# A change to a kernel

A Trainium2 kernel in raw Bass. Each change is traced through the code before it is run; then its result is given, and at the end why.

## The inputs

From the reference program:

~~~python
D_MODEL = 1024
BATCH = 1
SEQ = 512
DEPTH = 1
DEC_BATCH = 8
DEC_SEQ = 4
PAST_LEN = 1024
PAGE_SIZE = 128
HEAD_DIM = 64
CONV_CH = D_MODEL // 4
WINDOWS = (128, 512, 2048)
DILATIONS = (1, 4, 16)
N_DIL_GROUPS = len(WINDOWS)
HEADS_PER_GROUP = (D_MODEL - CONV_CH) // (N_DIL_GROUPS * HEAD_DIM)
N_ATTN_HEADS = N_DIL_GROUPS * HEADS_PER_GROUP
ATTN_WIDTH = N_ATTN_HEADS * HEAD_DIM
N_STEPS = WINDOWS[0] // DILATIONS[0]
N_KEYS = N_STEPS + 1
BLK = 128
CONV_K = 3
N_BUCKETS = 32
MAX_DISTANCE = WINDOWS[-1]
N_EXPERTS = 64
TOP_K = 8
N_ROUTE_GROUPS = 8
TOPK_GROUPS = 4
D_EXPERT = D_MODEL // 4
ROUTED_SCALE = 2.5
MOE_CHUNK = 512
RMS_EPS = 1e-6
N_PROJ = 3 * ATTN_WIDTH + 3 * CONV_CH
kernel_name = 'hymba_dilated_swa_shortconv_moe_step'
~~~

The reference program's inputs, by name, type and shape:

~~~text
x_prompt: float32 [1, 512, 1024]
x_sample: float32 [8, 4, 1024]
c_prompt: float32 [1, 1024]
c_sample: float32 [8, 1024]
cache_k_w128: float32 [1, 8, 128, 4, 64]
cache_v_w128: float32 [1, 8, 128, 4, 64]
cache_k_w512: float32 [1, 8, 512, 4, 64]
cache_v_w512: float32 [1, 8, 512, 4, 64]
cache_k_w2048: float32 [1, 8, 1024, 4, 64]
cache_v_w2048: float32 [1, 8, 1024, 4, 64]
state_conv: float32 [1, 8, 2, 256]
rel_bias: float32 [32, 12]
norm1_g: float32 [1, 1024]
norm2_g: float32 [1, 1024]
w_ada: float32 [1, 1024, 6144]
b_ada: float32 [1, 6144]
w_in: float32 [1, 1024, 3072]
q_norm_g: float32 [1, 64]
k_norm_g: float32 [1, 64]
conv_w: float32 [1, 3, 256]
w_o: float32 [1, 1024, 1024]
w_router: float32 [1, 1024, 64]
b_router: float32 [1, 64]
w_gate_e: float32 [1, 64, 1024, 256]
w_up_e: float32 [1, 64, 1024, 256]
w_down_e: float32 [1, 64, 256, 1024]
w_gate_s: float32 [1, 1024, 256]
w_up_s: float32 [1, 1024, 256]
w_down_s: float32 [1, 256, 1024]
~~~

## The kernel

This version passes the check below. Parts that the changes do not touch are left out, as marked.

~~~python
from contextlib import ExitStack
import numpy as np
import concourse.bass as bass
from concourse import mybir
F32 = mybir.dt.float32
BF16 = mybir.dt.bfloat16
I32 = mybir.dt.int32
ALU = mybir.AluOpType
ACT = mybir.ActivationFunctionType
AX = mybir.AxisListType.X
P = 128
D = 1024
KD = D // P
SEQ = 512
DIL = 4
PT_ = SEQ // DIL
B = 8
T = 4
NS = B * T
NTOK = SEQ + NS
TILES = 5
SAMPLE = 4
ORDER = [4, 0, 1, 2, 3]
G = 3
H = 4
DH = 64
GW = H * DH
AW = G * GW
CC = 256
NE = 64
FE = 256
NPROJ = 3 * AW + 3 * CC
WB = (128, 512, 1024)
DILS = (1, 4, 16)
STEPS = 128
NEG = -1.0e30
EPS = 1e-6
SEC = 6 * D
ADA_W = 256
ADA_N = SEC // ADA_W
ADA_1 = 2 * D // ADA_W
# ... lines 42 to 47 stand in the diff
KEYS = (128, 128, 64)
SEG = tuple(k + NS for k in KEYS)
SOFF = (0, SEG[0], SEG[0] + SEG[1])
SW = sum(SEG)
# ... lines 52 to 55 left out
def bucket(dist):
    if dist < 16:
        return dist
    large = 16 + int(np.float32(np.log(np.float32(dist) / np.float32(16))) / np.float32(np.log(2048 / 16))
                     * np.float32(16))
    return min(large, 31)
# ... lines 62 to 68 stand in the diff
def constants():
    c = np.zeros((P, CSTW), np.float32)
    def put(name, a):
        o, w = CST[name]
        c[:, o:o + w] = a
# ... lines 74 to 96 left out
    put("slot", s)
    put("tri8", np.broadcast_to((np.arange(8)[None, :] < np.arange(8)[:, None]).reshape(-1), (P, 64)))
# ... lines 99 to 104 stand in the diff
            x = 127 - y
            if v < 7:
# ... lines 107 to 149 left out
def ring_items():
    items = [("ada", i) for i in range(ADA_1)]
# ... lines 152 to 155 left out
def build(nc, a, out):
    (y_p, y_s, kp0, vp0, kp1, vp1, kp2, vp2, conv_p, ks0, vs0, ks1, vs1, ks2, vs2, conv_s) = out
    k_prompt, v_prompt, k_sample, v_sample = (kp0, kp1, kp2), (vp0, vp1, vp2), (ks0, ks1, ks2), (vs0, vs1, vs2)
    k_cache = (a["cache_k_w128"], a["cache_k_w512"], a["cache_k_w2048"])
    v_cache = (a["cache_v_w128"], a["cache_v_w512"], a["cache_v_w2048"])
    mods_d = nc.dram_tensor("mods_d", [1 + B, SEC], F32, kind="Internal").ap()
    new_d = nc.dram_tensor("new_d", [3, NS, AW], F32, kind="Internal").ap()
    bias_d = nc.dram_tensor("bias_d", [G * H, NVEC * VL], F32, kind="Internal").ap()
# ... lines 164 to 172 left out
    with ExitStack() as ctx:
        mem = ctx.enter_context(nc.sbuf_tensor("mem", [P, 53100], F32))
# ... lines 175 to 179 left out
        def at(off, *dims, parts=P):
            n = int(np.prod(dims))
            v = mem[0:parts, off:off + n]
            if len(dims) == 2:
                v = v.rearrange("p (a b) -> p a b", a=dims[0])
            elif len(dims) == 3:
                v = v.rearrange("p (a b c) -> p a b c", a=dims[0], b=dims[1])
            return v
        def tensor(*dims, parts=P):
            return at(take(int(np.prod(dims))), *dims, parts=parts)
        def sem(name):
            return ctx.enter_context(nc.semaphore(name))
        m_ring = take(RING * SLOT)
        m_hT = take(KD * NTOK)
        m_qk = take(2 * 6 * NTOK)
        m_vr = take(TILES * AW)
        m_kn = take(5 * PJ_W)
        m_mod = take(4 * D)
        m_smp = take(7 * D)
        m_att = take(3072)
        m_cv = take(3204)
        ring = [at(m_ring + SLOT * i, SLOT) for i in range(RING)]
# ... lines 202 to 209 left out
        sq = [at(m_kn + PJ_W * (3 + i), PJ_W) for i in range(2)]
        wt = [at(m_kn + PJ_W * i, PJ_W) for i in range(2)]
        m1 = [[at(m_mod + D * (2 * s + i), D) for i in range(2)] for s in range(2)]
# ... lines 213 to 222 stand in the diff
        crow = at(m_att, D, parts=1 + B)
# ... lines 224 to 230 stand in the diff
        gT = at(m_cv + 2 * (2 + SEQ) + 2 * NTOK, 2, NTOK)
        cst = tensor(CSTW)
        def const(name, parts=P, w=None):
# ... lines 234 to 242 stand in the diff
        gk = tensor(DH)
        rows19 = at(m_vr + P, CC, parts=19)
# ... lines 245 to 251 stand in the diff
        sp = tensor(SW)
        spT = at(m_kn + 2 * PJ_W, 2 * G, P)
        wr = at(m_smp + 6 * D, KD, NE)
# ... lines 255 to 291 left out
        pb = [ctx.enter_context(nc.psum_tensor(f"pb{i}", [P, 512], F32)) for i in range(8)]
        s_cst, s_oh, s_in, s_x = sem("s_cst"), sem("s_oh"), sem("s_in"), sem("s_x")
        s_ring = [sem(f"s_ring{i}") for i in range(RING)]
# ... lines 295 to 301 stand in the diff
        s_h, s_hTp, s_hT = sem("s_h"), sem("s_hTp"), sem("s_hT")
        s_pj, s_sq, s_var, s_sd, s_pjq, s_kn, s_pjv, s_cmul = (sem(n) for n in (
            "s_pj", "s_sq", "s_var", "s_sd", "s_pjq", "s_kn", "s_pjv", "s_cmul"))
        s_qkp, s_qk = sem("s_qkp"), sem("s_qk")
# ... lines 306 to 313 stand in the diff
        s_tb = [sem(f"s_tb{i}") for i in range(2)]
        s_S, s_add, s_mx, s_ex, s_P, s_Tp, s_T, s_O, s_Oe = (sem(n) for n in (
            "s_S", "s_add", "s_mx", "s_ex", "s_P", "s_Tp", "s_T", "s_O", "s_Oe"))
        s_wo, s_wg, s_x1 = sem("s_wo"), sem("s_wg"), sem("s_x1")
        s_caches, s_newrows = sem("s_caches"), sem("s_newrows")
        s_ss2, s_var2, s_sd2, s_h2, s_h2p, s_h2T = (sem(n) for n in (
            "s_ss2", "s_var2", "s_sd2", "s_h2", "s_h2p", "s_h2T"))
        s_h2w = [sem(f"s_h2w{i}") for i in range(2)]
        s_yw = [sem(f"s_yw{i}") for i in range(2)]
        s_lg, s_rz, s_sc, s_su, s_sg, s_hs, s_sd_, s_ysh, s_M, s_G, s_gw, s_rank, s_ecol, s_eT, s_meta = (
            sem(n) for n in ("s_lg", "s_rz", "s_sc", "s_su", "s_sg", "s_hs", "s_sd_", "s_ysh", "s_M", "s_G", "s_gw",
                             "s_rank", "s_ecol", "s_eT", "s_meta"))
        s_zero, s_zw, s_g2 = sem("s_zero"), sem("s_zw"), sem("s_g2")
        s_oneh, s_im, s_ix, s_tp, s_xa, s_xd, s_gc, s_upg, s_up, s_si, s_he, s_dn, s_ya, s_yd, s_ixs, s_sca = (
            sem(n) for n in ("s_oneh", "s_im", "s_ix", "s_tp", "s_xa", "s_xd", "s_gc", "s_upg", "s_up", "s_si", "s_he",
                             "s_dn", "s_ya", "s_yd", "s_ixs", "s_sca"))
        s_ga = [sem(f"s_ga{i}") for i in range(ET)]
        s_wgu = [sem(f"s_wgu{i}") for i in range(ET)]
        s_wdn = [sem(f"s_wdn{i}") for i in range(ET)]
# ... lines 333 to 338 stand in the diff
            return slice(P * j, P * j + (NS if j == SAMPLE else P))
        def nt(j):
            return NS if j == SAMPLE else P
# ... lines 342 to 345 left out
        @block.sync
        def _(eng):
# ... lines 348 to 363 stand in the diff
                        eng.wait_ge(s_wo, 5 * (i0 + 1))
                slot = ring[n % RING]
# ... lines 366 to 371 stand in the diff
                elif kind == "wo":
                    dst = slot[:, 0:KD * WO_W[i]].rearrange("p (k n) -> p k n", k=KD)
                    src = w_o[:, :, sum(WO_W[:i]):sum(WO_W[:i + 1])]
                elif kind == "sdown":
                    dst = slot[:, 0:2 * D].rearrange("p (k n) -> p k n", k=2)
                    src = a["w_down_s"].rearrange("z (k p) n -> p (z k) n", p=P)
                else:
                    dst = slot[:, 0:KD * FE].rearrange("p (k n) -> p k n", k=KD)
                    src = a["w_gate_s" if kind == "sgate" else "w_up_s"].rearrange("z (k p) n -> p (z k) n", p=P)
                eng.dma_start(dst, src).then_inc(s_ring[n % RING], 16)
                if n == 2:
                    for r in range(DIL):
                        eng.dma_start(x_t[:, r, :], xp[r]).then_inc(s_x, 16)
                    eng.dma_start(x_t[0:NS, SAMPLE, :], xs).then_inc(s_x, 16)
            eng.wait_ge(s_pjv, 10)
            for r in range(DIL):
                for g in range(G):
                    skip = max(0, SEQ - WB[g]) // DIL
# ... lines 390 to 402 stand in the diff
            for kv, dsts in ((1, k_sample), (2, v_sample)):
                for g in range(G):
                    eng.dma_start(dsts[g][0, :, WB[g] - T:, :, :].rearrange("b t h d -> b t (h d)"),
# ... lines 406 to 436 left out
            for s in range(ET):
                eng.wait_ge(s_wgu[s], 32 * (groups + 1))
# ... lines 439 to 445 stand in the diff
        def _(eng):
            eng.memset(relb[:], 1.0).then_inc(s_ones, 1)
            eng.dma_start(ohp[:], a["k_ohp"]).then_inc(s_oh, 16)
            eng.dma_start(ohs[:], a["k_ohs"]).then_inc(s_oh, 16)
            eng.dma_start(sel[:], a["k_sel"].rearrange("q (g t p) -> q g t p", g=G, t=T)).then_inc(s_oh, 16)
            eng.wait_ge(s_ones, 1)
            eng.dma_start(relb[0:32, :], a["rel_bias"]).then_inc(s_oh, 16)
            eng.dma_start(gq[:], a["q_norm_g"].to_broadcast([P, DH])).then_inc(s_small, 16)
            eng.dma_start(gk[:], a["k_norm_g"].to_broadcast([P, DH])).then_inc(s_small, 16)
            eng.dma_start(br[:], a["b_router"].to_broadcast([P, NE])).then_inc(s_small, 16)
            eng.wait_ge(s_bev, 5)
            eng.dma_start(bias_d, bv[:]).then_inc(s_bvw, 16)
            def mod_out(i):
                eng.wait_ge(s_mrow, i + 1)
                eng.dma_start(mods_d[:, ADA_W * i:ADA_W * (i + 1)], mrow[:, i % 4, :]).then_inc(s_modw[i % 4], 16)
# ... lines 461 to 492 stand in the diff
            for i in range(ADA_N - 4, ADA_N):
                mod_out(i)
            eng.wait_ge(s_bvw, 16)
            eng.wait_ge(s_h, TILES)
            def bias_table(h):
                for g, v0, nv in ((0, 0, 7), (1, 7, 1), (2, 8, 1)):
                    src = bass.AP(tensor=bias_d.tensor, offset=((g * H + h) * NVEC + v0) * VL,
                                  ap=[[1, P], [VL, nv], [1, P]])
                    eng.dma_start(tb[h % 2][:, v0:v0 + nv, :], src).then_inc(s_tb[h % 2], 16)
            bias_table(0)
# ... lines 503 to 525 stand in the diff
                        eng.dma_start(dst, src).then_inc(s_m2, 16)
            eng.dma_start(wr[:], a["w_router"].rearrange("z (k p) e -> p (z k) e", p=P)).then_inc(s_wr, 16)
# ... lines 528 to 557 left out
            with eng.Fori(0, groups) as i:
                for s in range(ET):
# ... lines 560 to 569 left out
                    eng.indirect_dma_start(out=y_d, out_offset=bass.IndirectOffsetOnAxis(ap=ixs[s][:, 0:1], axis=0),
                                           in_=yo[s][:], in_offset=None, compute_op=ALU.add).then_inc(s_sca, 16)
            eng.wait_ge(s_sca, 16 * ET * groups + 16)
            for s in range(ET):
                eng.wait_ge(s_ga[s], 16 * (groups + 1))
# ... lines 575 to 601 stand in the diff
                if j:
                    eng.wait_ge(s_ss1, j)
                eng.activation(junk[0:nt(j), :], x_t[0:nt(j), j, :], ACT.Square,
                               accum_out=ss1[0:nt(j), j:j + 1]).then_inc(s_ss1, 1)
# ... lines 606 to 612 stand in the diff
                    n = nt(tt)
                    eng.activation(hT[:, 4 * half:4 * half + 4, tok(tt)],
                                   pb[2 + half][:, 0:4 * n].rearrange("p (k n) -> p k n", k=4),
                                   ACT.Copy).then_inc(s_hT, 1)
            def qk_out(z):
# ... lines 618 to 620 left out
                dst = (qT, kT)[c // 2][:, 3 * (c % 2):3 * (c % 2) + 3, tok(tt)]
# ... lines 622 to 626 left out
                elif c >= 2:
                    for g, lo, hi in KSEG[c % 2]:
                        skip = max(0, SEQ - WB[g]) // DIL
                        base = PJ_W * (c % 2) - GW * g
                        dst = k_prompt[g].rearrange("z y (l r) h d -> (z y r) l (h d)", r=DIL)[tt]
                        eng.dma_start(dst[:, base + lo:base + hi], kn[z % 3][skip:P, lo:hi]
                                      ).then_inc(s_kout[z % 3], 16)
            for c in range(8):
                for j, tt in enumerate(ORDER if c < 6 else range(3)):
# ... lines 636 to 644 left out
                    elif z < 30:
                        eng.wait_ge(s_pj, z + 1)
                        eng.activation(v_r[0:n, tt, PJ_W * (c - 4):PJ_W * (c - 3)], pb[z % 2][0:n, 0:PJ_W],
                                       ACT.Copy).then_inc(s_pjv, 1)
                    elif z < 34:
                        eng.wait_ge(s_pj, z + 1)
                        dst = (uT, gT)[(z - 30) // 2][:, z % 2, :]
# ... lines 652 to 660 stand in the diff
                               pb[6 + o][0:NS, 0:2 * NS * G].rearrange("p (g e n) -> p g e n", g=G, e=2),
                               ACT.Copy).then_inc(s_snT, 1)
            eng.wait_ge(s_csT, 1)
            eng.activation(cso[:], pb[5][0:18, 0:CC], ACT.Copy).then_inc(s_cso, 1)
            eng.wait_ge(s_cso, 1)
            eng.dma_start(conv_p.rearrange("z y j c -> (z y j) c"), cso[0:2, :]).then_inc(s_cout, 16)
            eng.dma_start(conv_s.rearrange("z b j c -> (z b j) c"), cso[2:18, :]).then_inc(s_cout, 16)
            eng.wait_ge(s_smx, 1)
            eng.activation(sp[:], sp[:], ACT.Exp, bias=snm, accum_out=szs).then_inc(s_sex, 1)
            for u in range(18):
# ... lines 671 to 675 left out
                if u >= 2:
# ... lines 677 to 679 left out
                    eng.activation(catT[hb:hb + DH, 0:6, P * r:P * (r + 1)].rearrange("p (g e) n -> p e g n", e=2)[:, h // 2],
                                   pb[6][hb:hb + DH, 0:G * P].rearrange("p (g n) -> p g n", g=G),
                                   ACT.Copy).then_inc(s_Oe, 1)
                if u == 4:
                    eng.wait_ge(s_sPTp, 1)
                    eng.activation(spT[:, 0:2, :], pb[7][:, 0:256].rearrange("p (a b) -> p a b", a=2), ACT.Copy)
                    eng.activation(spT[0:64, 2, :], pb[7][0:64, 256:384], ACT.Copy).then_inc(s_sPT, 1)
                if u == 6:
                    eng.wait_ge(s_sPTp, 2)
                    eng.activation(spT[0:NS, 3:6, :], pb[7][0:NS, 0:384].rearrange("p (a b) -> p a b", a=3),
                                   ACT.Copy).then_inc(s_sPT, 1)
                if 1 <= u <= 16:
                    i = (u - 1) % 2
                    eng.wait_ge(s_Tp, 2 * u - 1)
                    if u >= 3:
                        eng.wait_ge(s_O, u - 2)
                    eng.activation(pT_t[i][:, 0:512], pb[4][:, :], ACT.Copy).then_inc(s_T, 1)
                    eng.wait_ge(s_Tp, 2 * u)
                    eng.activation(pT_t[i][:, 512:768], pb[5][:, 0:256], ACT.Copy).then_inc(s_T, 1)
            eng.wait_ge(s_spv, G * B)
            for hh in range(2):
                o = pb[7][DH * hh:DH * (hh + 1), 0:384].rearrange("p (q s n) -> p s q n", q=6, s=2)[:, hh]
                eng.activation(catT[DH * hh:DH * (hh + 1), 0:6, SEQ:NTOK], o, ACT.Copy).then_inc(s_sO, 1)
# ... lines 703 to 748 left out
            with eng.Fori(0, groups) as i:
                for s in range(ET):
# ... lines 751 to 756 left out
                    eng.wait_ge(s_dn, 2 * ET + 2 * t + 1)
                    eng.wait_ge(s_gc, t + 1)
                    eng.wait_ge(s_ixs, t + 1)
                    eng.activation(yo[s][:, 0:512], pb[2][:, :], ACT.Copy, scale=gcol[s]).then_inc(s_ya, 1)
            eng.wait_ge(s_cout, 32)
        @block.tensor
        def _(eng):
            ident, flip = const("ident"), const("flip")
# ... lines 765 to 779 stand in the diff
                    eng.wait_ge(s_bev, q - 3)
# ... lines 781 to 784 left out
                else:
                    mm = eng.matmul(pb[q % 4][0:G * H, 0:SW], lhsT=relb[0:32, :], rhs=ohs[:, SW * (q - 5):SW * (q - 4)],
# ... lines 787 to 824 stand in the diff
                for k in range(KD):
# ... lines 826 to 830 left out
            def qk_turn(z):
# ... lines 832 to 836 left out
                for m in range(3):
                    to, rows = pb[2 + z % 2][:, n * m:n * (m + 1)], kn[z % 3][0:n, P * m:P * (m + 1)]
                    if z < 10 and tt != SAMPLE:
                        last = eng.matmul(to, lhsT=rows, rhs=flip, start=True, stop=True)
                    else:
                        last = turn(to, rows, n)
                last.then_inc(s_qkp, 1)
            eng.wait_ge(s_hT, 2 * TILES)
            for c in range(8):
# ... lines 846 to 848 left out
                for j, tt in enumerate(ORDER if c < 6 else range(3)):
# ... lines 850 to 866 left out
                    if z == 29:
# ... lines 868 to 875 stand in the diff
                    hb, q = DH * (h % 2), 2 * g + h // 2
                    c0 = 2 * NS * g + NS * (h // 2)
                    mm = eng.matmul(pb[6 + h % 2][0:NS, c0:c0 + NS], lhsT=kT[hb:hb + DH, q, SEQ:NTOK],
# ... lines 879 to 881 left out
            eng.wait_ge(s_mrow, ADA_N)
            turn(pb[5][0:18, 0:P], csx[:, 0, :], P)
            turn(pb[5][0:18, P:CC], csx[:, 1, :], P).then_inc(s_csT, 1)
            eng.wait_ge(s_sco, G * B)
            eng.wait_ge(s_snT, 2)
            for g in range(G):
                turn(pb[7][:, SOFF[g]:SOFF[g] + KEYS[g]], st[0:KEYS[g], g, :], KEYS[g])
                last = turn(pb[7][:, SOFF[g] + KEYS[g]:SOFF[g] + SEG[g]], stn[:, g, :], NS)
# ... lines 890 to 892 left out
            for u in range(18):
# ... lines 894 to 919 left out
                if u == 4:
                    eng.wait_ge(s_sP, 1)
                    for g in range(G):
                        last = turn(pb[7][0:KEYS[g], P * g:P * (g + 1)], sp[:, SOFF[g]:SOFF[g] + KEYS[g]], P)
                    last.then_inc(s_sPTp, 1)
                if u == 6:
                    eng.wait_ge(s_sPT, 1)
                    for g in range(G):
                        last = turn(pb[7][0:NS, P * g:P * (g + 1)], sp[:, SOFF[g] + KEYS[g]:SOFF[g] + SEG[g]], P)
# ... lines 929 to 938 left out
                if u == 8:
                    eng.wait_ge(s_sPT, 2)
                    for g in range(G):
                        for hp in range(2):
                            q = 2 * g + hp
                            eng.matmul(pb[7][:, 64 * q:64 * (q + 1)], lhsT=v_r[0:NS, SAMPLE, P * q:P * (q + 1)],
                                       rhs=spT[0:NS, 3 + g, 64 * hp:64 * (hp + 1)], start=(q == 0), stop=False,
                                       skip_group_check=True)
                if 8 <= u < 16:
# ... lines 948 to 966 stand in the diff
            eng.wait_ge(s_Oe, 16)
# ... lines 968 to 1097 left out
        def _(eng):
            links = [0]
            def link(ins):
                links[0] += 1
                ins.then_inc(s_link, 1)
                eng.wait_ge(s_link, links[0])
            link(eng.memset(ss1, 1.0))
            link(eng.memset(ss2, 1.0))
# ... lines 1106 to 1144 stand in the diff
                                              in1=m1[s][0][0:n, :], op0=ALU.mult, op1=ALU.mult))
                eng.tensor_tensor(h_row[j % 2][0:n, :], h_row[j % 2][0:n, :], m1[s][1][0:n, :], ALU.add
                                  ).then_inc(s_h, 1)
# ... lines 1148 to 1160 stand in the diff
            scored = 0
            for c in range(8):
                for j, tt in enumerate(ORDER if c < 6 else range(3)):
                    n = nt(tt)
                    z = 5 * c + j if c < 6 else 30 + 3 * (c - 6) + j
                    if z < 20:
# ... lines 1167 to 1179 left out
                        rows = kn[z % 3][0:n, :].rearrange("p (h d) -> p h d", d=DH)
# ... lines 1181 to 1241 left out
            for u in range(16):
# ... lines 1243 to 1255 left out
                eng.wait_ge(s_add, u + 1)
                eng.tensor_reduce(nmx[:, i:i + 1], sc_t[i][:], AX, ALU.max, negate=True).then_inc(s_mx, 1)
# ... lines 1258 to 1264 stand in the diff
                    u, n, s = 5 * o + j, nt(tt), int(tt == SAMPLE)
                    eng.wait_ge(s_wo, u + 1)
                    eng.tensor_tensor(wt[u % 2][0:n, 0:w], pb[u % 2][0:n, 0:w], m2[s][0][0:n, c0:c0 + w], ALU.mult
# ... lines 1268 to 1292 left out
            for q in range(TILES * 8):
                last = eng.max(r_t8[:, 8 * q:8 * q + 8], r_sel[:, 8 * q:8 * q + 8])
# ... lines 1295 to 1304 left out
            link(eng.tensor_tensor(r3(r_eq), r3(r_eq), const("tri8").unsqueeze(1).to_broadcast([P, TILES, 64]), ALU.mult))
# ... lines 1306 to 1342 left out
            link(eng.tensor_scalar(r_cmp, r_incl, const("iotacol"), None, ALU.is_le))
# ... lines 1344 to 1358 left out
            def one_hot(s, t):
                e = eng.value_load(meta[0:1, bass.ds(t, 1)], min_val=0, max_val=NE - 1)
                for k in range(TILES):
                    last = eng.tensor_scalar(oneh[s][:, k, :], const("iota"), r_pos[:, bass.ds(e + NE * k, 1)],
                                             const("negt")[:, bass.ds(t, 1)], ALU.subtract, ALU.is_equal)
                last.then_inc(s_oneh, 1)
            def rows(s, t):
                eng.wait_ge(s_im, t + 1)
                link_rows(eng.tensor_scalar(imt[:, 0:1], pb[6][:, 2:3], const("negdummy"), const("dummy"), ALU.mult,
                                            ALU.add), 2 * t + 1)
# ... lines 1369 to 1391 left out
            with eng.Fori(0, groups) as i:
                for s in range(ET):
# ... lines 1394 to 1400 left out
                    rows(s, t + 2)
                    x_evac(1 - s, t + 1, i + 1 + s)
                    eng.wait_ge(s_dn, 2 * ET + 2 * t + 2)
# ... lines 1404 to 1410 stand in the diff
                link(eng.tensor_tensor(yf[tt][0:n, :], yf[tt][0:n, :], g2[s][0:n, :], ALU.mult))
                eng.tensor_tensor(yf[tt][0:n, :], yf[tt][0:n, :], x_t[0:n, tt, :], ALU.add).then_inc(s_fin, 1)
# ... lines 1413 to 1430 left out
~~~

## The check

Each version is built for the chip and then run in the instruction-level simulator with its race detector on. The run must end, and the outputs must be finite and agree with the reference within bounds. A version can fail by a data race, a semaphore race, a deadlock, NaN or inf, wrong values, a read of memory that it has not written, or a refusal by the build. The simulator fills memory that was never written with NaN and refuses most reads of bytes that still belong to an earlier tile. The race detector takes semaphore waits and drains, with what follows from them, as order. Queue order serves between TensorE's matmuls and transposes, except in the row-tile case below; on another engine it does not order a compute instruction's write after an earlier compute instruction's read, whatever the distance. It also counts as data races, when nothing orders them, two engines on one PSUM bank and 32-partition quadrant, reads included; two matmuls from different row tiles of one tiling mode into one bank and quadrant; and two Pool instructions in which different Q7 cores both read or both write the same 16 partitions, the cores being counted from each operand's start partition. A wait on an engine's compute instruction covers its earlier compute instructions. Most reads of SBUF or PSUM bytes last written under another tensor's name are refused, padding included.

## Change 1, to the kernel above

~~~diff
--- before.py
+++ after.py
@@ -42,6 +42,8 @@
 PJ_W = 384
 WO_W = (384, 384, 256)
 RING = 3
+KB = 3
+VB = 7
 SLOT = KD * PJ_W
 NVEC = 9
 VL = 2 * P
@@ -62,7 +64,7 @@
 CST = {}
 _off = 0
 for _name, _w in (("ident", P), ("flip", P), ("iota", P), ("upper", P), ("ones", P), ("smask", SW), ("negt", P), ("slot", 16),
-                  ("tri8", 64), ("dummy", 1), ("negdummy", 1), ("iotacol", 1)):
+                  ("tri8", 64), ("dummy", 1), ("negdummy", 1), ("iotacol", 1), ("each", P + NS)):
     CST[_name] = (_off, _w)
     _off += _w
 CSTW = _off
@@ -99,6 +101,11 @@
     put("dummy", (NTOK + i)[:, None])
     put("negdummy", -(NTOK + i)[:, None])
     put("iotacol", i[:, None])
+    e = np.zeros((P, P + NS), np.float32)
+    e[0, 0:P] = 1.0
+    for b in range(B):
+        e[1 + b, P + T * b:P + T * (b + 1)] = 1.0
+    put("each", e)
     ohp = np.zeros((33, NVEC, VL), np.float32)
     for v in range(NVEC):
         for y in range(VL):
@@ -213,10 +220,10 @@
         tb = [at(m_mod + NVEC * P * i, NVEC, P) for i in range(2)]
         ohp, ohs = at(m_smp, NVEC * VL, parts=33), at(m_smp + NVEC * VL, T * SW, parts=32)
         sel = at(m_smp + NVEC * VL + T * SW, G, T, P, parts=G * H)
-        k_buf = [at(m_smp + D * i, D) for i in range(2)]
-        q_buf = [at(m_smp + D * (2 + i), D) for i in range(2)]
-        prod = at(m_smp + D * 4, D)
-        v_buf = [at(m_smp + D * (5 + i), D) for i in range(2)]
+        k_buf = [at(m_smp + D * i, D) for i in range(KB)]
+        q_buf = [at(m_smp + D * (KB + i), D) for i in range(KB)]
+        prod = at(m_smp + D * 2 * KB, D)
+        v_buf = [at(m_smp + D * i, D) for i in range(VB)]
         m2 = [[at(m_smp + D * (3 * s + i), D) for i in range(3)] for s in range(2)]
         h_row = [at(m_att + D * i, D) for i in range(2)]
         junk = at(m_att + 2 * D, D)
@@ -224,7 +231,7 @@
         csig = at(m_att + D, D, parts=1 + B)
         sc_t = [at(m_att + 768 * i, 768) for i in range(2)]
         pT_t = [at(m_att + 768 * (2 + i), 768) for i in range(2)]
-        bv = at(m_att, NVEC * VL, parts=G * H)
+        bv = at(m_qk, NVEC * VL, parts=G * H)
         bs = at(m_cv, T * SW, parts=G * H)
         upP = at(m_cv, 2, 2 + SEQ)
         uT = at(m_cv + 2 * (2 + SEQ), 2, NTOK)
@@ -234,9 +241,6 @@
             o, width = CST[name]
             return cst[0:parts, o:o + (w or width)]
         cT = tensor(KD * (1 + B))
-        b_rows = at(m_vr, P, parts=64)
-        bT = tensor(64)
-        mT = tensor(2, 2 * (1 + B))
         mrow = tensor(4, ADA_W, parts=1 + B)
         relb = tensor(G * H, parts=33)
         gq = tensor(DH)
@@ -245,7 +249,7 @@
         t19 = tensor(2, 19)
         upS = tensor(2, B, 2 + T)
         csx = tensor(2, 18)
-        cso = tensor(CC, parts=18)
+        cso = at(m_kn + 4 * PJ_W, CC, parts=18)
         st = tensor(G, P)
         stn = at(m_kn + 4 * PJ_W, G, P, parts=NS)
         ts = tensor(SW)
@@ -295,7 +299,7 @@
         s_ones, s_csig, s_cs, s_small = sem("s_ones"), sem("s_csig"), sem("s_cs"), sem("s_small")
         s_cT, s_smallT = sem("s_cT"), sem("s_smallT")
         s_bmm, s_bev, s_bvw, s_tsmm, s_ts = sem("s_bmm"), sem("s_bev"), sem("s_bvw"), sem("s_tsmm"), sem("s_ts")
-        s_ada, s_mT, s_mTT, s_mrow = sem("s_ada"), sem("s_mT"), sem("s_mTT"), sem("s_mrow")
+        s_ada, s_mrow, s_each = sem("s_ada"), sem("s_mrow"), sem("s_each")
         s_modw = [sem(f"s_modw{i}") for i in range(4)]
         s_m1, s_m2, s_wr = sem("s_m1"), sem("s_m2"), sem("s_wr")
         s_ss1, s_var1, s_sd1, s_rs1 = sem("s_ss1"), sem("s_var1"), sem("s_sd1"), sem("s_rs1")
@@ -306,8 +310,8 @@
         s_kout = [sem(f"s_kout{i}") for i in range(3)]
         s_qout, s_vout, s_cout = sem("s_qout"), sem("s_vout"), sem("s_cout")
         s_link = sem("s_link")
-        s_kq = [sem(f"s_kq{i}") for i in range(2)]
-        s_vb = [sem(f"s_vb{i}") for i in range(2)]
+        s_kq = [sem(f"s_kq{i}") for i in range(KB)]
+        s_vb = [sem(f"s_vb{i}") for i in range(VB)]
         s_sco, s_snew, s_snT, s_sS, s_smx, s_sex, s_sP, s_sPTp, s_sPT, s_spv, s_sO = (sem(n) for n in (
             "s_sco", "s_snew", "s_snT", "s_sS", "s_smx", "s_sex", "s_sP", "s_sPTp", "s_sPT", "s_spv", "s_sO"))
         s_csx, s_csT, s_cso, s_conv = sem("s_csx"), sem("s_csT"), sem("s_cso"), sem("s_conv")
@@ -333,6 +337,21 @@
         s_lrow, s_all, s_yf, s_fin, s_yout = sem("s_lrow"), sem("s_all"), [sem(f"s_yf{i}") for i in range(TILES)], sem("s_fin"), sem("s_yout")
         block = ctx.enter_context(nc.Block())
         items = ring_items()
+        def scale_of(i):
+            return {1: "norm1_g", 4: "norm2_g"}.get(ADA_W * i // D)
+        landed = []
+        for n, (kind, i) in enumerate(items):
+            dmas = 1 if kind != "ada" else 3 if scale_of(i) else 2
+            landed.append((landed[n - RING] if n >= RING else 0) + 16 * dmas)
+        def ada_row(n, q):
+            return ring[n % RING][0:1 + B, KD * ADA_W + ADA_W * q:KD * ADA_W + ADA_W * (q + 1)]
+        copies = []
+        for caches, dsts in ((k_cache, k_sample), (v_cache, v_sample)):
+            for g in range(G):
+                per = (B, 2, 1)[g]
+                for b in range(0, B, per):
+                    copies.append((dsts[g][0, b:b + per].rearrange("b w h d -> b (w h d)")[:, 0:(WB[g] - T) * GW],
+                                   caches[g][0, b:b + per].rearrange("b w h d -> b (w h d)")[:, T * GW:]))
         def ring_uses(kind, i):
             return items.index((kind, i))
         def tok(j):
@@ -348,16 +367,13 @@
             eng.dma_start(cst[:], a["k_cst"]).then_inc(s_cst, 16)
             eng.dma_start(crow[0:1, :], a["c_prompt"]).then_inc(s_in, 16)
             eng.dma_start(crow[1:1 + B, :], a["c_sample"]).then_inc(s_in, 16)
-            eng.dma_start(b_rows[0:48, :], a["b_ada"].rearrange("z (n p) -> (z n) p", p=P)).then_inc(s_in, 16)
-            eng.dma_start(b_rows[48:56, :], a["norm1_g"].rearrange("z (n p) -> (z n) p", p=P)).then_inc(s_in, 16)
-            eng.dma_start(b_rows[56:64, :], a["norm2_g"].rearrange("z (n p) -> (z n) p", p=P)).then_inc(s_in, 16)
             eng.dma_start(rows19[0:16, :], a["state_conv"].rearrange("z b j c -> (z b j) c")).then_inc(s_in, 16)
             eng.dma_start(rows19[16:19, :], a["conv_w"].rearrange("z j c -> (z j) c")).then_inc(s_in, 16)
             for n, (kind, i) in enumerate(items):
                 if n >= RING:
                     k0, i0 = items[n - RING]
                     if k0 == "ada":
-                        eng.wait_ge(s_ada, i0 + 1)
+                        eng.wait_ge(s_mrow, i0 + 1)
                     elif k0 == "proj":
                         eng.wait_ge(s_pj, 5 * (i0 + 1) if i0 < 6 else 30 + 3 * (i0 - 5))
                     else:
@@ -366,6 +382,12 @@
                 if kind == "ada":
                     dst = slot[:, 0:KD * ADA_W].rearrange("p (k n) -> p k n", k=KD)
                     src = w_ada[:, :, ADA_W * i:ADA_W * (i + 1)]
+                    cols = [a["b_ada"][:, ADA_W * i:ADA_W * (i + 1)]]
+                    if scale_of(i):
+                        c0 = ADA_W * i % D
+                        cols.append(a[scale_of(i)][:, c0:c0 + ADA_W])
+                    for q, col in enumerate(cols):
+                        eng.dma_start(ada_row(n, q), col.to_broadcast([1 + B, ADA_W])).then_inc(s_ring[n % RING], 16)
                 elif kind == "proj":
                     dst = slot.rearrange("p (k n) -> p k n", k=KD)
                     src = w_in[:, :, PJ_W * i:PJ_W * (i + 1)]
@@ -390,13 +412,6 @@
                     dst = v_prompt[g].rearrange("z y (l r) h d -> (z y r) l (h d)", r=DIL)[r]
                     eng.dma_start(dst, v_r[skip:P, r, GW * g:GW * (g + 1)]).then_inc(s_vout, 16)
             eng.dma_start(new_d[2], v_r[0:NS, SAMPLE, :]).then_inc(s_vout, 16)
-            for kv, dsts in ((1, k_sample), (2, v_sample)):
-                for g in range(G):
-                    src = (k_cache, v_cache)[kv - 1][g].rearrange("z b w h d -> (z b) (w h d)")
-                    dst = dsts[g].rearrange("z b w h d -> (z b) (w h d)")
-                    n = (WB[g] - T) * GW
-                    eng.dma_start(dst[:, 0:n].rearrange("b (s x) -> s b x", s=16),
-                                  src[:, T * GW:].rearrange("b (s x) -> s b x", s=16)).then_inc(s_caches, 16)
             for i in range(3):
                 eng.wait_ge(s_kout[i], KOUT[i])
             eng.wait_ge(s_vout, 16 * (DIL * G + 1))
@@ -439,7 +454,7 @@
             for j, tt in enumerate(ORDER):
                 eng.wait_ge(s_fin, j + 1)
                 eng.dma_start(ys if tt == SAMPLE else yp[tt], yf[tt][0:nt(tt), :]).then_inc(s_yout, 16)
-            eng.wait_ge(s_caches, 16 * 6)
+            eng.wait_ge(s_caches, 16 * len(copies))
             eng.wait_ge(s_newrows, 16 * 6)
             eng.wait_ge(s_yout, 16 * TILES)
         @block.gpsimd
@@ -461,32 +476,24 @@
             def bcast(dst, sec, sample):
                 src = mods_d[1:1 + B, D * sec:D * (sec + 1)] if sample else mods_d[0:1, D * sec:D * (sec + 1)]
                 if sample:
-                    for b in range(B):
-                        yield dst[T * b:T * (b + 1), :], src[b:b + 1, :].to_broadcast([T, D])
+                    for t in range(T):
+                        yield dst[t:NS:T, :], src
                 else:
                     yield dst, src.to_broadcast([P, D])
-            for i in range(ADA_1):
-                mod_out(i)
-            for i in range(4):
-                eng.wait_ge(s_modw[i], 16 * (ADA_1 // 4))
-            for s in (1, 0):
-                for i, sec in ((0, 1), (1, 0)):
-                    for dst, src in bcast(m1[s][i], sec, s == 1):
-                        eng.dma_start(dst, src).then_inc(s_m1, 16)
             eng.wait_ge(s_ts, 1)
             for i in range(ADA_1, ADA_1 + 4):
                 mod_out(i)
             eng.wait_ge(s_qout, 32)
             for n in range(G * B):
                 g, b = sc_row(n)
-                if n >= 2:
-                    eng.wait_ge(s_sco, n - 1)
+                if n >= KB:
+                    eng.wait_ge(s_sco, n - KB + 1)
                 w = KEYS[g]
                 rows = k_cache[g][0, b].rearrange("(l r) h d -> l (r h d)", r=DILS[g])
-                eng.dma_start(k_buf[n % 2][0:w, 0:(GW if g == 0 else D)], rows[0:w, 0:(GW if g == 0 else D)]
-                              ).then_inc(s_kq[n % 2], 16)
+                eng.dma_start(k_buf[n % KB][0:w, 0:(GW if g == 0 else D)], rows[0:w, 0:(GW if g == 0 else D)]
+                              ).then_inc(s_kq[n % KB], 16)
                 qsrc = new_d[0, T * b:T * (b + 1), GW * g:GW * (g + 1)].unsqueeze(0).to_broadcast([w, T, GW])
-                eng.dma_start(q_buf[n % 2][0:w, :].rearrange("p (t n) -> p t n", t=T), qsrc).then_inc(s_kq[n % 2], 16)
+                eng.dma_start(q_buf[n % KB][0:w, :].rearrange("p (t n) -> p t n", t=T), qsrc).then_inc(s_kq[n % KB], 16)
                 if n % 5 == 2 and n > 2:
                     mod_out(ADA_1 + 4 + 2 * (n // 5 - 1))
                     mod_out(ADA_1 + 5 + 2 * (n // 5 - 1))
@@ -503,23 +510,24 @@
             bias_table(1)
             def values(n):
                 g, b = sc_row(n)
-                if n >= 2:
-                    eng.wait_ge(s_spv, n - 1)
+                if n >= VB:
+                    eng.wait_ge(s_spv, n - VB + 1)
                 w = KEYS[g]
                 rows = v_cache[g][0, b].rearrange("(l r) h d -> l (r h d)", r=DILS[g])
-                eng.dma_start(v_buf[n % 2][0:w, 0:(GW if g == 0 else D)], rows[0:w, 0:(GW if g == 0 else D)]
-                              ).then_inc(s_vb[n % 2], 16)
-            values(0)
-            values(1)
+                eng.dma_start(v_buf[n % VB][0:w, 0:(GW if g == 0 else D)], rows[0:w, 0:(GW if g == 0 else D)]
+                              ).then_inc(s_vb[n % VB], 16)
+            eng.wait_ge(s_sco, G * B)
+            for n in range(VB):
+                values(n)
             eng.wait_ge(s_add, H)
             bias_table(2)
             eng.wait_ge(s_add, 2 * H)
             bias_table(3)
-            for n in range(2, G * B):
+            for n in range(VB, G * B):
                 values(n)
             eng.wait_ge(s_spv, G * B)
             for i in range(4):
-                eng.wait_ge(s_modw[i], 16 * (ADA_N // 4))
+                eng.wait_ge(s_modw[i], 16 * ((ADA_N - ADA_1) // 4))
             for s in (1, 0):
                 for i, sec in ((0, 2), (1, 4), (2, 3)):
                     for dst, src in bcast(m2[s][i], sec, s == 1):
@@ -575,27 +583,11 @@
             eng.nop().then_inc(s_all, 1)
         @block.scalar
         def _(eng):
-            eng.wait_ge(s_in, 16 * 7)
+            eng.wait_ge(s_in, 16 * 4)
             eng.activation(csig[:], crow[:], ACT.Sigmoid).then_inc(s_csig, 1)
             eng.wait_ge(s_cT, 2)
             eng.activation(cT[:], pb[6][:, 0:72], ACT.Copy).then_inc(s_smallT, 1)
-            eng.activation(bT[:], pb[6][:, 128:192], ACT.Copy).then_inc(s_smallT, 1)
             eng.activation(t19[:].rearrange("p a b -> p (a b)"), pb[6][:, 192:230], ACT.Copy).then_inc(s_smallT, 1)
-            for q in range(9):
-                eng.wait_ge(s_bmm, q + 1)
-                if q < 5:
-                    w = 512 if q < 4 else 256
-                    eng.activation(bv[:, 512 * q:512 * q + w], pb[q % 4][0:G * H, 0:w], ACT.Copy).then_inc(s_bev, 1)
-                else:
-                    eng.activation(bs[:, SW * (q - 5):SW * (q - 4)], pb[q % 4][0:G * H, 0:SW],
-                                   ACT.Copy).then_inc(s_bev, 1)
-            def row_out(i):
-                eng.wait_ge(s_mTT, i + 1)
-                if i >= 4:
-                    eng.wait_ge(s_modw[i % 4], 16 * (i // 4))
-                eng.activation(mrow[:, i % 4, :], pb[6 + i % 2][0:1 + B, 0:ADA_W],
-                               ACT.Copy).then_inc(s_mrow, 1)
-            eng.wait_ge(s_bvw, 16)
             eng.wait_ge(s_x, 16 * TILES)
             eng.wait_ge(s_var1, 1)
             for j in range(TILES):
@@ -606,7 +598,19 @@
             eng.wait_ge(s_var1, 2)
             eng.activation(rs1, ss1, ACT.Sqrt).then_inc(s_sd1, 1)
             for i in range(ADA_1):
-                row_out(i)
+                half, c0 = 1 - ADA_W * i // D, ADA_W * i % D
+                eng.wait_ge(s_each, i + 1)
+                eng.activation(m1[0][half][:, c0:c0 + ADA_W], pb[6 + i % 2][:, 0:ADA_W], ACT.Copy)
+                eng.activation(m1[1][half][0:NS, c0:c0 + ADA_W], pb[6 + i % 2][0:NS, ADA_W:2 * ADA_W],
+                               ACT.Copy).then_inc(s_m1, 1)
+            for q in range(9):
+                eng.wait_ge(s_bmm, q + 1)
+                if q < 5:
+                    w = 512 if q < 4 else 256
+                    eng.activation(bv[:, 512 * q:512 * q + w], pb[q % 4][0:G * H, 0:w], ACT.Copy).then_inc(s_bev, 1)
+                else:
+                    eng.activation(bs[:, SW * (q - 5):SW * (q - 4)], pb[q % 4][0:G * H, 0:SW],
+                                   ACT.Copy).then_inc(s_bev, 1)
             for j, tt in enumerate(ORDER):
                 for half in range(2):
                     eng.wait_ge(s_hTp, 2 * j + half + 1)
@@ -652,9 +656,11 @@
                         eng.activation(dst[:, 0:SEQ], pb[z % 2][:, :], ACT.Copy)
                         eng.activation(dst[:, SEQ:NTOK], pb[2 + z % 2][:, 0:NS], ACT.Copy).then_inc(s_pjv, 1)
                     if 1 <= z <= 20:
+                        if z == 1:
+                            eng.wait_ge(s_bvw, 16)
                         qk_out(z - 1)
-                row_out(ADA_1 + 2 * c)
-                row_out(ADA_1 + 2 * c + 1)
+                    if 2 <= z < 2 + len(copies):
+                        eng.dma_start(*copies[z - 2]).then_inc(s_caches, 16)
             eng.wait_ge(s_snew, 1)
             for o in range(2):
                 eng.activation(stn[:].rearrange("p g (e o n) -> p o g e n", e=2, o=2)[:, o],
@@ -765,15 +771,38 @@
             def turn(dst, src, parts):
                 return eng.transpose(dst, src, ident[0:parts, 0:parts])
             def ring_in(n):
-                eng.wait_ge(s_ring[n % RING], 16 * (n // RING + 1))
+                eng.wait_ge(s_ring[n % RING], landed[n])
             eng.wait_ge(s_cst, 16)
             eng.wait_ge(s_cs, 1)
             for k in range(KD):
                 last = turn(pb[6][:, 9 * k:9 * k + 9], csig[:, P * k:P * (k + 1)], 9)
             last.then_inc(s_cT, 1)
-            turn(pb[6][:, 128:192], b_rows[:], 64)
             turn(pb[6][:, 192:211], rows19[:, 0:P], 19)
             turn(pb[6][:, 211:230], rows19[:, P:CC], 19).then_inc(s_cT, 1)
+            def ada(i):
+                n = ring_uses("ada", i)
+                ring_in(n)
+                w = ring[n % RING][:, 0:KD * ADA_W].rearrange("p (k n) -> p k n", k=KD)
+                if i >= 2:
+                    eng.wait_ge(s_mrow, i - 1)
+                for k in range(KD):
+                    mm = eng.matmul(pb[4 + i % 2][0:1 + B, 0:ADA_W], lhsT=cT[:, 9 * k:9 * k + 9], rhs=w[:, k, :],
+                                    start=(k == 0), stop=(k == KD - 1))
+                mm.then_inc(s_ada, 1)
+            def to_tokens(i):
+                eng.wait_ge(s_mrow, i + 1)
+                if i >= 2:
+                    eng.wait_ge(s_m1, i - 1)
+                each = const("each", parts=1 + B)
+                eng.matmul(pb[6 + i % 2][:, 0:ADA_W], lhsT=each[:, 0:P], rhs=mrow[:, i % 4, :], start=True, stop=True)
+                eng.matmul(pb[6 + i % 2][0:NS, ADA_W:2 * ADA_W], lhsT=each[:, P:P + NS], rhs=mrow[:, i % 4, :],
+                           start=True, stop=True).then_inc(s_each, 1)
+            eng.wait_ge(s_smallT, 2)
+            for i in range(ADA_1):
+                ada(i)
+                if i:
+                    to_tokens(i - 1)
+            to_tokens(ADA_1 - 1)
             eng.wait_ge(s_oh, 64)
             for q in range(9):
                 if q >= 4:
@@ -787,38 +816,13 @@
                                     start=True, stop=True)
                 mm.then_inc(s_bmm, 1)
             eng.wait_ge(s_bev, 9)
+            eng.wait_ge(s_m1, ADA_1)
             for g in range(G):
                 for t in range(T):
                     c0 = SW * t + SOFF[g]
                     mm = eng.matmul(pb[7][:, SOFF[g]:SOFF[g] + SEG[g]], lhsT=sel[:, g, t, :], rhs=bs[:, c0:c0 + SEG[g]],
                                     start=(t == 0), stop=(t == T - 1))
             mm.then_inc(s_tsmm, 1)
-            def ada(i):
-                n = ring_uses("ada", i)
-                ring_in(n)
-                w = ring[n % RING][:, 0:KD * ADA_W].rearrange("p (k n) -> p k n", k=KD)
-                if i >= 2:
-                    eng.wait_ge(s_mT, i - 1)
-                for m in range(2):
-                    for k in range(KD):
-                        mm = eng.matmul(pb[4 + i % 2][:, 9 * m:9 * (m + 1)], lhsT=w[:, k, P * m:P * (m + 1)],
-                                        rhs=cT[:, 9 * k:9 * k + 9], start=(k == 0), stop=(k == KD - 1))
-                mm.then_inc(s_ada, 1)
-            def ada_rows(i):
-                eng.wait_ge(s_mT, i + 1)
-                if i >= 2:
-                    eng.wait_ge(s_mrow, i - 1)
-                for m in range(2):
-                    last = turn(pb[6 + i % 2][0:9, P * m:P * (m + 1)],
-                                mT[:, i % 2, 9 * m:9 * m + 9], P)
-                last.then_inc(s_mTT, 1)
-            eng.wait_ge(s_smallT, 3)
-            eng.wait_ge(s_ts, 1)
-            for i in range(ADA_1):
-                ada(i)
-                if i:
-                    ada_rows(i - 1)
-            ada_rows(ADA_1 - 1)
             for j, tt in enumerate(ORDER):
                 n = nt(tt)
                 eng.wait_ge(s_h, j + 1)
@@ -868,8 +872,6 @@
                         eng.wait_ge(s_qk, 20)
                 ada(ADA_1 + 2 * c)
                 ada(ADA_1 + 2 * c + 1)
-                ada_rows(ADA_1 + 2 * c)
-                ada_rows(ADA_1 + 2 * c + 1)
             eng.wait_ge(s_mrow, ADA_N)
             for h in (0, 2, 1, 3):
                 for g in range(G):
@@ -948,19 +950,19 @@
                     for n in range(3 * (u - 8), 3 * (u - 7)):
                         g, b = sc_row(n)
                         w = KEYS[g]
-                        eng.wait_ge(s_vb[n % 2], 16 * (n // 2 + 1))
+                        eng.wait_ge(s_vb[n % VB], 16 * (n // VB + 1))
                         for hp in range(2):
                             q = 2 * g + hp
                             o = pb[7][:, 64 * q:64 * (q + 1)].rearrange("p (s n) -> p s n", s=2)
                             pr = spT[0:w, g, 64 * hp:64 * (hp + 1)].rearrange("p (s n) -> p s n", s=2)
                             if g == 0:
-                                mm = eng.matmul(o[:, :, T * b:T * (b + 1)], lhsT=v_buf[n % 2][0:w, P * hp:P * (hp + 1)],
+                                mm = eng.matmul(o[:, :, T * b:T * (b + 1)], lhsT=v_buf[n % VB][0:w, P * hp:P * (hp + 1)],
                                                 rhs=pr[:, :, T * b:T * (b + 1)], start=False, stop=(n == 23),
                                                 skip_group_check=True)
                             else:
                                 for t in range(T):
                                     mm = eng.matmul(o[:, :, T * b + t:T * b + t + 1],
-                                                    lhsT=v_buf[n % 2][0:w, GW * t + P * hp:GW * t + P * (hp + 1)],
+                                                    lhsT=v_buf[n % VB][0:w, GW * t + P * hp:GW * t + P * (hp + 1)],
                                                     rhs=pr[:, :, T * b + t:T * b + t + 1], start=False, stop=(n == 23),
                                                     skip_group_check=True)
                         mm.then_inc(s_spv, 1)
@@ -1106,39 +1108,37 @@
             eng.wait_ge(s_csig, 1)
             eng.tensor_tensor(csig[:], csig[:], crow[:], ALU.mult).then_inc(s_cs, 1)
             eng.nop().then_inc(s_var1, 1)
-            eng.wait_ge(s_smallT, 3)
-            for sec in (1, 4):
-                link(eng.tensor_scalar(bT[:, 8 * sec:8 * sec + 8], bT[:, 8 * sec:8 * sec + 8], 1.0, None, ALU.add))
+            eng.wait_ge(s_smallT, 2)
             for m in range(2):
                 link(eng.tensor_copy(upS[:, m, :, 0:2], t19[:, m, 0:16].rearrange("p (b j) -> p b j", j=2)))
             eng.wait_ge(s_small, 48)
             link(eng.tensor_scalar(gq[:], gq[:], DH ** -0.5, None, ALU.mult))
-            eng.wait_ge(s_tsmm, 1)
-            eng.tensor_tensor(ts[:], pb[7][:, 0:SW], const("smask"), ALU.add).then_inc(s_ts, 1)
             eng.wait_ge(s_ss1, TILES)
             eng.tensor_scalar(ss1, ss1, 1.0 / D, EPS, ALU.mult, ALU.add).then_inc(s_var1, 1)
             eng.wait_ge(s_sd1, 1)
             link(eng.reciprocal(rs1, rs1))
             def ada_evac(i):
+                n = ring_uses("ada", i)
                 eng.wait_ge(s_ada, i + 1)
-                if i >= 2:
-                    eng.wait_ge(s_mTT, i - 1)
-                dst = mT[:, i % 2, :].rearrange("p (m c) -> p m c", m=2)
-                sec = i * ADA_W // D
-                add = eng.tensor_tensor(dst, pb[4 + i % 2][:, 0:18].rearrange("p (m c) -> p m c", m=2),
-                                        bT[:, 2 * i:2 * i + 2].unsqueeze(2).to_broadcast([P, 2, 9]), ALU.add)
-                if sec in (1, 4):
+                if 4 <= i < ADA_1 + 4:
+                    eng.wait_ge(s_each, i - 3)
+                elif i >= 4:
+                    eng.wait_ge(s_modw[i % 4], 16 * ((i - ADA_1) // 4))
+                dst = mrow[:, i % 4, :]
+                add = eng.tensor_tensor(dst, pb[4 + i % 2][0:1 + B, 0:ADA_W], ada_row(n, 0), ALU.add)
+                if scale_of(i):
                     link(add)
-                    g0 = (48 if sec == 1 else 56) + 2 * (i - sec * D // ADA_W)
-                    eng.tensor_tensor(dst, dst, bT[:, g0:g0 + 2].unsqueeze(2).to_broadcast([P, 2, 9]),
-                                      ALU.mult).then_inc(s_mT, 1)
-                else:
-                    add.then_inc(s_mT, 1)
+                    add = eng.scalar_tensor_tensor(out=dst, in0=dst, scalar=1.0, in1=ada_row(n, 1), op0=ALU.add,
+                                                   op1=ALU.mult)
+                add.then_inc(s_mrow, 1)
             for i in range(ADA_1):
                 ada_evac(i)
-            eng.wait_ge(s_m1, 16 * 2 * (B + 1))
+            eng.wait_ge(s_m1, ADA_1)
             for j, tt in enumerate(ORDER):
                 n, s = nt(tt), int(tt == SAMPLE)
+                if j == 2:
+                    eng.wait_ge(s_tsmm, 1)
+                    eng.tensor_tensor(ts[:], pb[7][:, 0:SW], const("smask"), ALU.add).then_inc(s_ts, 1)
                 if j >= 2:
                     eng.wait_ge(s_hTp, 2 * j - 2)
                 link(eng.scalar_tensor_tensor(out=h_row[j % 2][0:n, :], in0=x_t[0:n, tt, :], scalar=rs1[0:n, tt:tt + 1],
@@ -1148,13 +1148,13 @@
             def score(n):
                 g, b = sc_row(n)
                 w = KEYS[g]
-                eng.wait_ge(s_kq[n % 2], 32 * (n // 2 + 1))
+                eng.wait_ge(s_kq[n % KB], 32 * (n // KB + 1))
                 if n:
                     eng.wait_ge(s_sco, n)
-                kk = k_buf[n % 2][0:w, 0:GW].unsqueeze(1).to_broadcast([w, T, GW]) if g == 0 else \
-                    k_buf[n % 2][0:w, :].rearrange("p (t n) -> p t n", t=T)
+                kk = k_buf[n % KB][0:w, 0:GW].unsqueeze(1).to_broadcast([w, T, GW]) if g == 0 else \
+                    k_buf[n % KB][0:w, :].rearrange("p (t n) -> p t n", t=T)
                 link(eng.tensor_tensor(prod[0:w, :].rearrange("p (t n) -> p t n", t=T), kk,
-                                       q_buf[n % 2][0:w, :].rearrange("p (t n) -> p t n", t=T), ALU.mult))
+                                       q_buf[n % KB][0:w, :].rearrange("p (t n) -> p t n", t=T), ALU.mult))
                 eng.tensor_reduce(st[0:w, g, :].rearrange("p (h b t) -> p b t h", h=H, b=B)[:, b],
                                   prod[0:w, :].rearrange("p (t h d) -> p t h d", t=T, h=H), AX, ALU.add
                                   ).then_inc(s_sco, 1)
@@ -1258,7 +1258,7 @@
                 if u:
                     norm(u - 1)
             norm(15)
-            eng.wait_ge(s_m2, 16 * 3 * (B + 1))
+            eng.wait_ge(s_m2, 16 * 3 * (T + 1))
             for o in range(3):
                 c0, w = sum(WO_W[:o]), WO_W[o]
                 for j, tt in enumerate(ORDER):
@@ -1404,7 +1404,7 @@
                     eng.tensor_scalar(yo[s][:, 512:D], pb[3][:, :], gcol[s], None, ALU.mult).then_inc(s_yd, 1)
                     eng.wait_ge(s_sca, 16 * t + 16)
                     eng.tensor_copy(ixs[1 - s], ix[1 - s]).then_inc(s_ixs, 1)
-            eng.wait_ge(s_g2, 16 * (B + 1))
+            eng.wait_ge(s_g2, 16 * (T + 1))
             for j, tt in enumerate(ORDER):
                 n, s = nt(tt), int(tt == SAMPLE)
                 eng.wait_ge(s_yf[tt], 16)
~~~

### Trace

1. The hunks, in the diff's order.
 - Constants: `KB = 3`, `VB = 7`, and a constant "each" of 160 columns.
 - `k_buf`, `q_buf`, `prod` and `v_buf` are laid out again inside `m_smp`; `bv` moves from `m_att` to `m_qk`.
 - `b_rows`, `bT` and `mT` go. `cso` moves from its own tensor to `m_kn + 4 * PJ_W`.
 - Semaphores: `s_mT` and `s_mTT` go, `s_each` comes, `s_kq` and `s_vb` grow.
 - Helpers `scale_of`, `landed`, `ada_row` and `copies`. On sync, bias rows go into the ring slots and the cache copies leave.
 - On gpsimd, `bcast` is by t, the m1 broadcast is gone, and the waits use `KB` and `VB`.
 - On scalar, m1 is evacuated from pb6/7, `bv`/`bs` come later, and the cache copies are issued.
 - On tensor, `ada` gives rows into pb4/5, `to_tokens` writes pb6/7, and the bias matmuls move later.
 - On vector, `ada_evac` writes `mrow`, and `ts` is made at j == 2.

2. Ring slots. `ada_row` occupies columns 2048 to 2560 of a 3072-column slot, on partitions 0 to 8, so the weights at 0 to 2047 stay clear. Sections 1 and 4 have `scale_of`, so i = 4..7 and 16..19 give 3 DMAs and the other ada items give 2. `landed` adds the count three items back, and `ring_in` waits for that full sum. Refilling waits `s_mrow >= i0 + 1`. That is the vector evacuation, which reads both rows and itself follows `s_ada`, hence the weight reads. Closed.

3. `s_in` falls to 64: two crow DMAs and two rows19 DMAs, 4 × 16. `s_smallT` falls to 2: the cT and t19 copies. Both agree.

4. The first eight ada items. `ada(0)` writes pb4, `ada(1)` pb5, and `ada(2)` waits `s_mrow >= 1`, the evacuation of item 0. `to_tokens(0)` writes pb6 after `s_smallT >= 2`, so ACT has finished with pb6. `to_tokens(2)` waits `s_m1 >= 1`. The second matmul of a pair clears bits in the same bank through its start flag, but the first group has already stopped, and the Trainium skill's PSUM page says only bits are cleared, not data. Both use partitions 0 to 8 for K, hence row tile 0. ACT copies 128 rows, then 32 rows, and increments after the second. `half` is 1 for i = 0..3 (section 0, shift) and 0 for i = 4..7 (scale), which agrees with the use of `m1[s][0]` as factor and `m1[s][1]` as addend. Closed.

5. `mrow` slots. Item 4 waits `s_each >= 1`, item 11 waits `s_each >= 8`, the last of eight. Item 12 waits `s_modw[0] >= 16`, the DMA of item 8; item 23 waits `s_modw[3] >= 48`, that of item 19. The final gpsimd wait is 16 × 4 per semaphore, and 16 items over 4 gives 4. Closed as counts.

6. Does vector now wait on its own scores? `ada_evac(16)` needs `mod_out(12)`, issued at n = 7, which needs `s_sco >= 5`; `ada_evac(22)` needs `mod_out(18)`, at n = 22, so `s_sco >= 20`. The lines that place the scores and later evacuations in the vector loop are left out, so this stays open.

7. `bv` in `m_qk`: 2304 columns in 6528. The first printed `qT` writer is `qk_out(0)`, called at z == 1 behind `eng.wait_ge(s_bvw, 16)`. The gpsimd DMA needs only `s_bev >= 5`, which ACT gives earlier. Closed.

8. `ts` at j == 2. PE issues the tsmm matmuls before its first `s_h` wait, and `s_bev` and `s_m1` come from ACT without vector's h rows, so no cycle. PE next prints a write to pb7 after `s_mrow >= 24`, which follows `ts` on vector. Closed.

9. `m_smp`. k slots use D-blocks 0 to 2, q slots 3 to 5, prod block 6: exactly 7D. The first load follows `s_ts`, after the last read of `ohp`, `ohs` and `sel`. Load 3 waits `s_sco >= 1`. `v_buf` covers all seven blocks and starts only after `s_sco >= 24`. Value 7 waits `s_spv >= 1`, and PE's wait on slot 0 is then 32. m2 and `wr` come after `s_spv >= 24`. Closed.

10. `copies`: per cache 1 + 4 + 8 = 13, so 26, issued at z = 2..27; sync waits 16 × 26. m2 counts T + 1 = 5 DMAs per vector, and `dst[t:NS:T, :]` takes rows t, t+4, ..., eight rows for eight batches. Agrees.

11. `cso` now lies at `m_kn + 4 * PJ_W`, 256 columns on partitions 0 to 17. A neighbouring unchanged line reads `stn = at(m_kn + 4 * PJ_W, G, P, parts=NS)`: 384 columns on partitions 0 to 31, from the same start. Every byte of `cso` is a byte of `stn`. Are their lives separate?
 - ACT, in order: after `s_snew`, two activations write `stn`, each with `s_snT`. Then `eng.wait_ge(s_csT, 1)` and `eng.activation(cso[:], pb[5][0:18, 0:CC], ACT.Copy).then_inc(s_cso, 1)`.
 - PE, in order: the two `csx` transposes, the second incrementing `s_csT`. Then waits `s_sco >= 24` and `s_snT >= 2`, then `turn(pb[7][...], stn[:, g, :], NS)` for g = 0, 1, 2.

12. Does anything hold the `cso` write until those transposes have read `stn`? `s_csT` is incremented before PE reaches them. `s_snT` runs from ACT to PE and covers only the `stn` writes. ACT's next wait that could depend on the transposes is `s_smx`, after the `cso` write and its DMAs. So the write of partitions 0 to 17, columns 0 to 255 and the PE reads of `stn` for g = 0 and 1 are unordered.

13. Could the moment of the run avoid it? With no wait between them, the pair is unordered on every schedule. If ACT goes first, PE also transposes conv state in place of the sample's new-key scores for g = 0 and 1, so values would be spoiled as well. Before the change `cso` was a tensor of its own.

14. Weighing. The overlap of `cso` with `stn` is certain and shown wholly by printed lines. The self-wait of step 6 is only possible and depends on unseen lines. Wrong values would follow from the same overlap, but the race detector meets the unordered write and read during the run. The forecast is a data race in SBUF between the scalar copy into `cso` and the TensorE reads of `stn`.

Verdict before the run: it fails with a data race (chance of passing: 4 in 100).

### Result

The version failed with a data race.

~~~text
RaceCondition: Single-core race (core 0)
WRITE(mem) without proper synchronization with prior op WRITE(mem) which is Activation instruction #169, but this WRITE is only synchronized with Activation instructions through #168.
Prior Instruction I-965 : ACT Activation wait:S[s_snew]>=1 out=[dt.float32@mem_set+25472:[[53100, 32], [64, 6], [1, 32]]] in=[dt.float32@pb6_set:[[512, 32], [1, 192]], 0, 1, 0] func=ActivationFunctionType.Copy  update:S[s_snT]++1
Current Instruction I-968 : ACT Activation wait:S[s_csT]>=1 out=[dt.float32@mem_set+25472:[[53100, 18], [1, 256]]] in=[dt.float32@pb5_set:[[512, 18], [1, 256]], 0, 1, 0] func=ActivationFunctionType.Copy  update:S[s_cso]++1
~~~

## Trying a fix

Steps 11 and 12 found this overlap. `I-965` writes `stn` and `I-968` writes `cso`, both at `mem_set+25472`; the wait `S[s_csT]>=1` reaches only Activation instruction #168, so #169 is uncovered. A repair can put the `cso` write after TensorE's reads of `stn`.

~~~diff
--- before.py
+++ after.py
@@ -667,4 +667,5 @@
                                pb[6 + o][0:NS, 0:2 * NS * G].rearrange("p (g e n) -> p g e n", g=G, e=2),
                                ACT.Copy).then_inc(s_snT, 1)
+            eng.wait_ge(s_smx, 1)
             eng.wait_ge(s_csT, 1)
             eng.activation(cso[:], pb[5][0:18, 0:CC], ACT.Copy).then_inc(s_cso, 1)
@@ -703,4 +704,5 @@
                     eng.wait_ge(s_Tp, 2 * u)
                     eng.activation(pT_t[i][:, 512:768], pb[5][:, 0:256], ACT.Copy).then_inc(s_T, 1)
+            eng.wait_ge(s_cout, 32)
             eng.wait_ge(s_spv, G * B)
             for hh in range(2):
~~~

`s_smx` likely follows the vector engine's use of the pb7 scores, hence the `stn` transposes and, through `s_snT`, both `stn` writes. The early `s_cout` wait puts the two DMA reads before `s_sO` and any later reuse of the block. A deadlock would need `s_smx` to depend on `s_cso` in a left-out line, which is unlikely. Step 6's wait has passed, since `s_csT` follows `s_mrow` at 24. A later hidden fault is the main risk. Chance of passing: 77 in 100.

The patched version passed the check.

The run confirms that, with both waits added, the check passes; neither wait was run alone, and the patched version was not run on a chip. The patch cures the overlap by order and keeps the shared place. That `s_smx` follows the `stn` transposes was guessed at left-out lines. Whether the early `s_cout` wait is needed is not shown by the printed lines. The `s_smx` wait holds the `cso` copy back further than those transposes require; a semaphore on the last of them would be a closer place to mend.

## Why change 1 failed

The deciding rule comes from the message: issue order on ACT did not order these two writes to the same bytes; a wait whose signal follows the first write does. TensorE raises `s_csT` before it waits for `s_snT`, so `s_csT` gives no such order. Before the change, `cso` had a tensor of its own.

On a chip, the same overlap lets `cso` overwrite `stn` while PE transposes g = 0 and 1, with no semaphore between; the overview page of the Trainium skill calls such unsynced access a real hazard, so a chip could give wrong values (not run).

The trace in hindsight. Steps 11 and 12 decided it. Step 14 names the wrong pair where it forecasts a race "between the scalar copy into `cso` and the TensorE reads of `stn`": the message reports two ACT writes. Step 11 listed both without asking whether anything separated them. The write-read pair is also unordered by the printed code, but no run shows it reported.

Step 6 was left open because lines are left out. The patched version keeps those lines and passes the check, so that self-wait does not block there. Its counts, 5 and 20, recount correctly, as do 26 copies, 64 for `s_in` and `landed`.

To carry over. When a buffer is moved into a shared region, list every other name whose bytes overlap it and find what orders each of their writes and reads against those of the new one. For two writes from the same ScalarE queue, look for a semaphore wait or a drain.
